# A change to a kernel

A Trainium2 kernel in Tile for eight cores. Each change is traced through the code before it is run; then its result is given, and at the end why.

## The inputs

From the reference program:

~~~python
D_MODEL = 1024
BATCH = 1
SEQ = 512
DEPTH = 1
GRID_W = 64
CTX_LEN = 256
N_MOD = 6
NORM_EPS = 1e-6
FOURIER_GROUPS = 4
FOURIER_GROUP_DIM = 64
FOURIER_WIDTH = FOURIER_GROUPS * FOURIER_GROUP_DIM
DIFF_HEADS = 6
DIFF_HEAD_DIM = 64
DIFF_VALUE_DIM = 2 * DIFF_HEAD_DIM
DIFF_QK_WIDTH = DIFF_HEADS * 2 * DIFF_HEAD_DIM
DIFF_V_WIDTH = DIFF_HEADS * DIFF_VALUE_DIM
IN_WIDTH = FOURIER_WIDTH + 2 * DIFF_QK_WIDTH + DIFF_V_WIDTH
MIX_WIDTH = FOURIER_WIDTH + DIFF_V_WIDTH
QUERY_BLOCK = 128
ROPE_BASE = 10000.0
ROPE_AXIS_DIM = DIFF_HEAD_DIM // 2
N_EXPERTS = 64
TOP_K = 8
N_EXPERT_GROUPS = 8
TOP_K_GROUPS = 4
D_EXPERT = 256
ROUTED_SCALE = 2.5
EXPERT_BLOCK = 128
kernel_name = "hybrid_fourier_diffattn_moe_dit"
_drawn_inputs = setup_float32
def setup_float32(seed: int = 0) -> dict:
    key = jax.random.key(0)
    ks = jax.random.split(key, 26)
    def nrm(k, shape, scale):
        return jax.random.normal(k, shape, jnp.float32) * scale
    def gain(k, shape):
        return 1.0 + 0.1 * jax.random.normal(k, shape, jnp.float32)
    d = D_MODEL
    return {
        "x": nrm(ks[0], (BATCH, SEQ, d), 1.0),
        "c": nrm(ks[1], (BATCH, d), 1.0),
        "ctx": nrm(ks[2], (BATCH, CTX_LEN, d), 1.0),
        "c_ctx": nrm(ks[3], (d,), 1.0),
        "w_mod": nrm(ks[4], (DEPTH, d, N_MOD * d), d ** -0.5),
        "b_mod": nrm(ks[5], (DEPTH, N_MOD * d), 0.02),
        "g_attn_pre": gain(ks[6], (DEPTH, d)),
        "g_attn_post": gain(ks[7], (DEPTH, d)),
        "w_in": nrm(ks[8], (DEPTH, d, IN_WIDTH), d ** -0.5),
        "w_fourier": nrm(ks[9], (DEPTH, FOURIER_GROUPS, FOURIER_GROUP_DIM, FOURIER_GROUP_DIM), FOURIER_GROUP_DIM ** -0.5),
        "lambda_q1": nrm(ks[10], (DEPTH, DIFF_HEAD_DIM), 0.1),
        "lambda_k1": nrm(ks[11], (DEPTH, DIFF_HEAD_DIM), 0.1),
        "lambda_q2": nrm(ks[12], (DEPTH, DIFF_HEAD_DIM), 0.1),
        "lambda_k2": nrm(ks[13], (DEPTH, DIFF_HEAD_DIM), 0.1),
        "g_subln": gain(ks[14], (DEPTH, DIFF_VALUE_DIM)),
        "w_out": nrm(ks[15], (DEPTH, MIX_WIDTH, d), MIX_WIDTH ** -0.5),
        "g_ffn_pre": gain(ks[16], (DEPTH, d)),
        "g_ffn_post": gain(ks[17], (DEPTH, d)),
        "w_router": nrm(ks[18], (DEPTH, d, N_EXPERTS), d ** -0.5),
        "router_bias": nrm(ks[19], (DEPTH, N_EXPERTS), 0.01),
        "w_gate": nrm(ks[20], (DEPTH, N_EXPERTS, d, D_EXPERT), d ** -0.5),
        "w_up": nrm(ks[21], (DEPTH, N_EXPERTS, d, D_EXPERT), d ** -0.5),
        "w_down": nrm(ks[22], (DEPTH, N_EXPERTS, D_EXPERT, d), D_EXPERT ** -0.5),
        "ws_gate": nrm(ks[23], (DEPTH, d, D_EXPERT), d ** -0.5),
        "ws_up": nrm(ks[24], (DEPTH, d, D_EXPERT), d ** -0.5),
        "ws_down": nrm(ks[25], (DEPTH, D_EXPERT, d), D_EXPERT ** -0.5),
    }
def setup_float32(seed=0):
    import zlib
    import numpy as np
    out = dict(_drawn_inputs(seed))
    spreads = {}
    factors = {}
    for name, (base, spread) in spreads.items():
        noise = np.random.default_rng([zlib.crc32(name.encode()), seed]).standard_normal(out[name].shape)
        drawn = base * np.exp(spread * noise) if base else spread * noise
        out[name] = jnp.asarray(drawn.astype(out[name].dtype))
    for name, factor in factors.items():
        out[name] = (out[name] * factor).astype(out[name].dtype)
    return out
def setup_inputs():
    return {k: jnp.asarray(v).astype(jnp.bfloat16) for k, v in setup_float32(0).items()}
~~~

## The kernel

This version passes the check below. Parts that the changes do not touch are left out, as marked.

~~~python
import numpy as np
from concourse import bass, mybir
F32 = mybir.dt.float32
F16 = mybir.dt.float16
BF = mybir.dt.bfloat16
AL = mybir.AluOpType
AF = mybir.ActivationFunctionType
AX = mybir.AxisListType
# ... lines 9 to 14 stand in the diff
        "c_ctx": (ALL,),
        "w_mod": (None, ALL, None),
    }
def _tables():
    n = np.arange(512)
    ang = 2 * np.pi * ((n[:, None] * n[None, :]) % 512) / 512
    cn, sn = np.cos(ang), np.sin(ang)
    dft = np.stack([cn, sn], 0).reshape(2, 4, 128, 512).transpose(2, 0, 1, 3)
    m = np.arange(64)
    a64 = 2 * np.pi * ((m[:, None] * m[None, :]) % 64) / 64
    nrm = 1.0 / np.sqrt(512 * 64)
    cs64 = np.concatenate([np.cos(a64) * nrm, -np.sin(a64) * nrm], 1)
    row, col = np.repeat(np.arange(8), 64), np.tile(np.arange(64), 8)
    inv = 10000.0 ** (-np.arange(0, 32, 2, dtype=np.float64) / 32)
    cos, sin = np.zeros((128, 512)), np.zeros((128, 512))
    perm = np.zeros((128, 128))
    for p in range(128):
        d = p % 64
        axis, half, f = d // 32, (d % 32) // 16, d % 16
        th = (row if axis == 0 else col) * inv[f]
        cos[p] = np.cos(th)
        sin[p] = np.sin(th) * (-1.0 if half == 0 else 1.0)
        perm[p + 16 if half == 0 else p - 16, p] = 1.0
    consts = np.concatenate([np.eye(128), perm, cos, sin], 1)
    rank = np.zeros((8, 128, 2), np.float32)
    rank[:6, :, 0] = 1.0
    rank[6:, :, 1] = 1.0
    esel = np.zeros((8, 64, 8, 128))
# ... lines 43 to 60 stand in the diff
    def mm(o, l, r, start, stop):
        nc.tensor.matmul(o, l, r, start=start, stop=stop, skip_group_check=True)
    from contextlib import ExitStack
    with ExitStack() as es:
        P = es.enter_context(tc.sbuf_pool(name="keep", bufs=1))
# ... lines 66 to 77 stand in the diff
            inc = cc.remote_dma_broadcast_einops(dst, src, remote_sem=sem[i], **kw)
# ... lines 79 to 87 stand in the diff
        cosT = consts[:, 256:768]
        sinT = consts[:, 768:1280]
        vr = S1.tile([81, 128], BF, name="vr")
        lamt = S1.tile([128, 4, 64], BF, name="lamt")
        wi = S1.tile([128, 4, 8, 128], BF, name="wi")
# ... lines 93 to 99 stand in the diff
        esel = P.tile([64, 8, 128], F16, name="esel")
# ... lines 101 to 107 stand in the diff
            if len(last) >= 4:
                tc.add_manual_dep(d.ins, last[-4].ins.name, mybir.DependencyInfo(
                    mybir.DependencyClass.Sync, mybir.DependencyReason.DATA), reason="pace bulk loads")
            last.append(d)
        def small(o, i):
            nc.gpsimd.dma_start(out=o, in_=i)
        nc.sync.dma_start(out=cT[:, 0:1], in_=ins["c"][0, :].unsqueeze(1))
        nc.sync.dma_start(out=cT[:, 1:2], in_=ins["c_ctx"][:].unsqueeze(1))
        nc.sync.dma_start(out=wmod[:, 0:2048], in_=ins["w_mod"][0, :, 0:2048])
        nc.sync.dma_start(out=consts[:, 0:256], in_=d_consts[:, 0:256])
        for a in range(4):
            bulk(xt[:, a, :], ins["x"][0, a * 128:(a + 1) * 128, :])
        for a in range(2):
            bulk(xt[:, 4 + a, :], ins["ctx"][0, a * 128:(a + 1) * 128, :])
        small(vr[0:48, :], ins["b_mod"][0, :].rearrange("(a p) -> a p", p=128))
        for i, nm in enumerate(["g_attn_pre", "g_attn_post", "g_ffn_pre", "g_ffn_post"]):
            small(vr[48 + 8 * i:56 + 8 * i, :], ins[nm][0, :].rearrange("(a p) -> a p", p=128))
        small(vr[80:81, :], ins["g_subln"][0:1, :])
# ... lines 126 to 131 stand in the diff
                nc.sync.dma_start(out=consts[:, 256:1280], in_=d_consts[:, 256:1280])
            for h in range(2):
                bulk(wi[:, i, 4 * h:4 * h + 4], ins["w_in"][0, 512 * h:512 * h + 512, ds(off, 128)].rearrange("(k p) c -> p k c", p=128))
        nc.sync.dma_start(out=rank[:], in_=d_rank[ds(pid, 1), :, :].rearrange("a p c -> (a p) c"))
        nc.sync.dma_start(out=wf[:], in_=ins["w_fourier"][0, ds(par * 2, 2), :, :].rearrange("g c d -> c g d"))
        nc.sync.dma_start(out=xown[:], in_=ins["x"][0, ds(pid * 64, 64), :])
        bulk(dft[:, 0], d_dft[:, 0])
        bulk(dft[:, 1], d_dft[:, 1])
        bulk(wmod[:, 2048:4096], ins["w_mod"][0, :, 2048:4096])
        bulk(wmod[:, 4096:6144], ins["w_mod"][0, :, 4096:6144])
        for r in range(8):
            row = (256 + 128 * r) if r < 6 else 128 * (r - 6)
            bulk(wo[:, r, :], ins["w_out"][0, row:row + 128, :])
        nc.sync.dma_start(out=wr[:], in_=ins["w_router"][0].rearrange("(k p) e -> p k e", p=128))
        nc.sync.dma_start(out=esel[:], in_=d_esel[ds(pid, 1), :, :, :].rearrange("a e j m -> (a e) j m"))
        for i, nm in enumerate(["ws_gate", "ws_up"]):
            for h in range(2):
                bulk(wsg[:, i, 4 * h:4 * h + 4], ins[nm][0, 512 * h:512 * h + 512].rearrange("(k p) f -> p k f", p=128))
        for h in range(2):
            bulk(wsd[:, h, :], ins["ws_down"][0, 128 * h:128 * h + 128, :])
# ... lines 152 to 163 stand in the diff
        nc.vector.tensor_copy(identb[:], ident)
        four = S1.tile([128, 512], F32, name="four")
        b2 = S1.tile([128, 256], F16, name="b2")
        nc.gpsimd.memset(b2[:], 0.0)
        epst = P.tile([128, 1], F32, name="epst")
        nc.gpsimd.memset(epst[:], EPS)
        nc.scalar.preload_act_table_set("natural_log_exp_and_others")
        def sigm(dst, src):
            nc.scalar.activation(dst, src, AF.Exp, scale=-1.0)
            nc.vector.tensor_scalar(dst, dst, 1.0e30, 1.0, AL.min, AL.add)
            nc.vector.reciprocal(dst, dst)
# ... lines 175 to 180 stand in the diff
        ax = P.tile([128, 8], F32, name="ax")
        ac = P.tile([128, 8], F32, name="ac")
        gm2 = P.tile([128, 8], F32, name="gm2")
        a2 = P.tile([128, 8], F32, name="a2")
        gm5 = P.tile([128, 8], F32, name="gm5")
        gsub = P.tile([128, 1], F32, name="gsub")
        xT = P.tile([128, 8, 64], F32, name="xT")
        lam = P.tile([128, 1], F32, name="lam")
        send = S1.tile([128, 512], F16, name="send")
        with tc.psum_pool(name="ps1", bufs=1) as PS, tc.sbuf_pool(name="w1", bufs=1) as W:
            th = W.tile([128, 2], F32, name="th")
            sigm(th[:], cT[:])
            sl16 = P.tile([128, 2], F16, name="sl16")
            nc.vector.tensor_tensor(sl16[:], th[:], cT[:], AL.mult)
            pm = PS.tile([128, 512], F32, name="pm", tag="m", bufs=2)
            for j in range(16):
                mm(pm[:, 2 * j:2 * j + 2], wmod[:, j * 128:(j + 1) * 128], sl16[:], True, True)
            msend = S1.tile([128, 32], F32, name="msend")
            nc.vector.tensor_copy(msend[:], pm[:, 0:32])
            bcast(mrecv[:], msend[:], 0, repeat="R p f -> S p R f")
            pv = PS.tile([128, 1024], BF, name="pv", tag="m", bufs=2)
            nc.tensor.transpose(pv[:, 0:81], vr[:], identb[0:81, 0:81])
            nc.vector.tensor_copy(vcol[:], pv[:, 0:81])
            lp = W.tile([128, 2, 64], F32, name="lp")
            nc.vector.tensor_tensor(lp[:], lamt[:, 0:4:2, :], lamt[:, 1:4:2, :], AL.mult)
            ls = W.tile([128, 2], F32, name="ls")
            nc.vector.reduce_sum(ls[:], lp[:], axis=AX.X)
            le = W.tile([128, 2], F32, name="le")
            nc.scalar.activation(le[:], ls[:], AF.Exp)
            lm = W.tile([128, 1], F32, name="lm")
# ... lines 211 to 217 stand in the diff
                junk = W.tile([128, 1024], BF, name="junk", bufs=2)
                if i % 2 == 0:
                    nc.scalar.activation(junk[:], xt[:, i, :], AF.Square, accum_out=ss[:, i:i + 1])
                else:
                    nc.vector.scalar_tensor_tensor(junk[:], xt[:, i, :], 1.0, xt[:, i, :], AL.mult, AL.mult, accum_out=ss[:, i:i + 1])
                rs = W.tile([128, 1], F32, name="rs")
                powm(rs[:], ss[:, i:i + 1], 1024.0)
                xn = W.tile([128, 1024], F16, name="xn", bufs=2)
                nc.vector.tensor_scalar(xn[:], xt[:, i, :], rs[:], None, AL.mult)
                pt = PS.tile([128, 8, 128], F16, name="pt", tag="t", bufs=2)
                for k in range(8):
                    nc.tensor.transpose(pt[:, k, :], xn[:, k * 128:(k + 1) * 128], ident)
                if i % 2 == 0:
                    nc.vector.tensor_copy(xnT[:, :, i * 128:(i + 1) * 128], pt[:])
                else:
                    nc.scalar.copy(xnT[:, :, i * 128:(i + 1) * 128], pt[:])
            pxo = PS.tile([128, 8, 128], BF, name="pxo", tag="t", bufs=2)
            for k in range(8):
                nc.tensor.transpose(pxo[:, k, 0:64], xown[:, k * 128:(k + 1) * 128], identb[0:64, 0:64])
            nc.vector.tensor_copy(xT[:], pxo[:, :, 0:64])
            ms = W.tile([128, 16, 2], F32, name="ms")
            nc.vector.reduce_sum(ms[:].rearrange("p j v -> p (j v)"), mrecv[:].rearrange("p r f -> p f r"), axis=AX.X)
            nc.vector.tensor_tensor(modx[:, 0:16], ms[:, :, 0], vcol[:, 0:16], AL.add)
            nc.vector.tensor_tensor(modc[:, 0:16], ms[:, :, 1], vcol[:, 0:16], AL.add)
            nc.vector.scalar_tensor_tensor(ax[:], modx[:, 8:16], 1.0, vcol[:, 48:56], AL.add, AL.mult)
            nc.vector.scalar_tensor_tensor(ac[:], modc[:, 8:16], 1.0, vcol[:, 48:56], AL.add, AL.mult)
            for k in range(8):
                nc.vector.tensor_scalar(hT[:, k, 0:512], xnT[:, k, 0:512], ax[:, k:k + 1], modx[:, k:k + 1], AL.mult, AL.add)
                if k % 2 == 0:
                    nc.vector.tensor_scalar(hT[:, k, 512:768], xnT[:, k, 512:768], ac[:, k:k + 1], modc[:, k:k + 1], AL.mult, AL.add)
                else:
                    nc.scalar.activation(hT[:, k, 512:768], xnT[:, k, 512:768], AF.Identity, scale=ac[:, k:k + 1], bias=modc[:, k:k + 1])
            KT = S1.tile([128, 768], F16, name="KT")
            QT = S1.tile([128, 512], F16, name="QT")
            V = S1.tile([128, 6, 128], F16, name="V")
            for wi_i, dst in ((0, QT), (1, KT)):
                pq = PS.tile([128, 512], F32, name="pq", tag="m", bufs=2)
                for k in range(8):
                    mm(pq[:], wi[:, wi_i, k, :], hT[:, k, 0:512], k == 0, k == 7)
                qs = W.tile([128, 512], F16, name="qs")
                nc.scalar.copy(qs[:], pq[:])
                pp = PS.tile([128, 1024], F32, name="pp", tag="s", bufs=2)
                mm(pp[:, 0:512], perm, qs[:], True, True)
                t1 = W.tile([128, 512], F16, name="t1")
                nc.vector.tensor_tensor(t1[:], qs[:], cosT, AL.mult)
                t2 = W.tile([128, 512], F16, name="t2")
                nc.vector.tensor_tensor(t2[:], pp[:, 0:512], sinT, AL.mult)
                nc.vector.tensor_tensor(dst[:, 0:512], t1[:], t2[:], AL.add)
            pk = PS.tile([128, 512], F32, name="pk", tag="m", bufs=2)
            for k in range(8):
                mm(pk[:, 0:256], wi[:, 1, k, :], hT[:, k, 512:768], k == 0, k == 7)
            nc.scalar.copy(KT[:, 512:768], pk[:, 0:256])
            for h, (t0, t1_) in enumerate(((0, 4), (4, 6))):
                pvv = PS.tile([128, 4, 128], F32, name="pvv", tag="m", bufs=2)
                for t in range(t0, t1_):
                    for k in range(8):
                        mm(pvv[:, t - t0, :], hT[:, k, t * 128:(t + 1) * 128], wi[:, 2, k, :], k == 0, k == 7)
                nc.scalar.copy(V[:, t0:t1_, :], pvv[:, 0:t1_ - t0, :])
            po = PS.tile([128, 512], F32, name="po", tag="m", bufs=2)
            for qb in range(4):
                Pn = []
                for m in range(2):
                    ps = PS.tile([128, 1024], F32, name="ps", tag="s", bufs=2)
                    lo, hi = 64 * m, 64 * m + 64
                    mm(ps[:, 0:512], QT[lo:hi, qb * 128:(qb + 1) * 128], KT[lo:hi, 0:512], True, True)
                    mm(ps[:, 512:768], QT[lo:hi, qb * 128:(qb + 1) * 128], KT[lo:hi, 512:768], True, True)
                    mx = W.tile([128, 1], F32, name=f"mx{m}", bufs=2)
                    nc.vector.reduce_max(mx[:], ps[:, 0:768], axis=AX.X)
                    nb = W.tile([128, 1], F32, name=f"nb{m}", bufs=2)
                    nc.vector.tensor_scalar(nb[:], mx[:], -0.125, None, AL.mult)
                    pe = W.tile([128, 768], F16, name=f"pe{m}", bufs=2)
                    l = W.tile([128, 1], F32, name=f"l{m}", bufs=2)
                    nc.scalar.activation(pe[:], ps[:, 0:768], AF.Exp, bias=nb[:], scale=0.125, accum_out=l[:])
                    rl = W.tile([128, 1], F32, name=f"rl{m}", bufs=2)
                    nc.vector.reciprocal(rl[:], l[:])
                    pn = W.tile([128, 768], F16, name=f"pn{m}", bufs=2)
                    if m == 0:
                        nc.vector.tensor_scalar(pn[:], pe[:], rl[:], None, AL.mult)
# ... lines 296 to 299 left out
                nc.vector.tensor_tensor(A[:], Pn[0][:], Pn[1][:], AL.add)
                pt2 = PS.tile([128, 8, 128], F16, name="pt2", tag="t", bufs=2)
                for kt in range(6):
                    nc.tensor.transpose(pt2[:, kt, :], A[:, kt * 128:(kt + 1) * 128], ident)
                AT = W.tile([128, 6, 128], F16, name="AT", bufs=2)
                nc.scalar.copy(AT[:], pt2[:, 0:6, :])
                for kt in range(6):
                    mm(po[:, qb * 128:(qb + 1) * 128], V[:, kt, :], AT[:, kt, :], kt == 0, kt == 5)
            pf = PS.tile([128, 512], F32, name="pf", tag="m", bufs=2)
            for k in range(8):
                mm(pf[:], wi[:, 3, k, :], hT[:, k, 0:512], k == 0, k == 7)
            fT = W.tile([128, 512], F16, name="fT")
            nc.scalar.copy(fT[:], pf[:])
            pb = PS.tile([128, 512], F32, name="pb", tag="m", bufs=2)
            for g in range(2):
                for cs in range(2):
                    mm(pb[64 * g:64 * g + 64, cs * 64:cs * 64 + 64], cs64[:, cs * 64:cs * 64 + 64], wf[:, g, :], True, True)
# ... lines 317 to 320 left out
            Gt = W.tile([128, 4, 256], F16, name="Gt")
            for h in range(2):
                pg_ = PS.tile([128, 2, 256], F32, name="pg_", tag="m", bufs=2)
                for t in range(2):
                    mm(pg_[:, t, :], fT[:, (2 * h + t) * 128:(2 * h + t + 1) * 128], b2[:], True, True)
                nc.scalar.copy(Gt[:, 2 * h:2 * h + 2, :], pg_[:])
            pfo = PS.tile([128, 512], F32, name="pfo", tag="m", bufs=2)
            for cs in range(2):
                for t in range(4):
                    mm(pfo[:], Gt[:, t, cs * 128:(cs + 1) * 128], dft[:, cs, t, :], cs == 0 and t == 0, cs == 1 and t == 3)
            nc.vector.tensor_scalar(four[:], pfo[:], rank[:, 1:2], None, AL.mult)
            sq = W.tile([128, 512], BF, name="sq")
            nc.scalar.activation(sq[:], po[:], AF.Square)
            pss = PS.tile([128, 1024], F32, name="pss", tag="s", bufs=2)
            mm(pss[:, 0:512], ones[:], sq[:], True, True)
# ... lines 336 to 338 left out
            nc.vector.scalar_tensor_tensor(mix[:], po[:], gsub[:], rso[:], AL.mult, AL.mult)
            nc.vector.tensor_tensor(send[:], mix[:], four[:], AL.add)
            bcast(xrecv[:], send[:].rearrange("p (s f) -> p s f", s=8), 1, rearrange="R p S f -> S p R f")
            pm2 = PS.tile([128, 512], F32, name="pm2", tag="m", bufs=2)
            for j in range(32):
                mm(pm2[:, j:j + 1], wmod[:, (16 + j) * 128:(17 + j) * 128], sl16[:, 0:1], True, True)
            msend2 = P.tile([128, 32], F32, name="msend2")
            nc.vector.tensor_copy(msend2[:], pm2[:, 0:32])
            bcast(mrecv2[:], msend2[:], 2, repeat="R p f -> S p R f")
            ms2 = W.tile([128, 32], F32, name="ms2")
            nc.vector.reduce_sum(ms2[:], mrecv2[:].rearrange("p r f -> p f r"), axis=AX.X)
            nc.vector.tensor_tensor(modx[:, 16:48], ms2[:], vcol[:, 16:48], AL.add)
            nc.vector.tensor_tensor(gm2[:], modx[:, 16:24], vcol[:, 56:64], AL.mult)
            nc.vector.scalar_tensor_tensor(a2[:], modx[:, 32:40], 1.0, vcol[:, 64:72], AL.add, AL.mult)
            nc.vector.tensor_tensor(gm5[:], modx[:, 40:48], vcol[:, 72:80], AL.mult)
            py = PS.tile([128, 8, 64], F32, name="py", tag="m", bufs=2)
            for j in range(8):
                for r in range(8):
                    mm(py[:, j, :], wo[:, r, j * 128:(j + 1) * 128], xrecv[:, r, :], r == 0, r == 7)
            def colb(v):
                return v.unsqueeze(2).to_broadcast([128, 8, 64])
            def rowb(v):
                return v.unsqueeze(1).to_broadcast([128, 8, 64])
            def rstd64(src):
                sqq = W.tile([128, 8, 64], BF, name="sqq")
                nc.scalar.activation(sqq[:], src, AF.Square)
                pr = PS.tile([128, 64], F32, name="pr", tag="t", bufs=2)
                for j in range(8):
                    mm(pr[:], ones[:], sqq[:, j, :], j == 0, j == 7)
                r_ = W.tile([128, 64], F32, name="r_")
                powm(r_[:], pr[:], 1024.0)
                return r_
            r1 = rstd64(py[:])
            x1 = P.tile([128, 8, 64], F32, name="x1")
            u1 = W.tile([128, 8, 64], F32, name="u1")
            nc.vector.tensor_tensor(u1[:], py[:], colb(gm2[:]), AL.mult)
            nc.vector.tensor_tensor(u1[:], u1[:], rowb(r1[:]), AL.mult)
            nc.vector.tensor_tensor(x1[:], u1[:], xT[:], AL.add)
            r2 = rstd64(x1[:])
# ... lines 378 to 389 stand in the diff
            nc.vector.tensor_tensor(sel[:].rearrange("p g e -> p (g e)"), sc[:], rb[:], AL.add)
            g8 = W.tile([64, 8, 8], F32, name="g8")
            for g in range(8):
                nc.vector.max(g8[:, g, :], sel[:, g, :])
            NEG = -1.0e30
            gsx = W.tile([64, 12], F32, name="gsx")
            nc.vector.memset(gsx[:], NEG)
            nc.vector.tensor_tensor(gsx[:, 0:8], g8[:, :, 0], g8[:, :, 1], AL.add)
            t8 = W.tile([64, 8], F32, name="t8")
# ... lines 399 to 403 left out
            nc.vector.tensor_scalar(gpen[:], grep[:, 0:8], -2.0e30, NEG, AL.is_gt, AL.mult)
            msel = W.tile([64, 8, 8], F32, name="msel")
            nc.vector.tensor_tensor(msel[:], sel[:], gpen[:].unsqueeze(2).to_broadcast([64, 8, 8]), AL.add)
# ... lines 407 to 413 left out
            nc.vector.tensor_scalar(rep[:], rep[:], -2.0e30, None, AL.is_lt)
            nc.vector.scalar_tensor_tensor(wts[:], rep[:], 1.0, sc[:], AL.mult, AL.mult, accum_out=wsum[:])
            nc.vector.tensor_scalar(wsum[:], wsum[:], 1e-20, None, AL.add)
            rws = W.tile([64, 1], F32, name="rws")
            nc.vector.reciprocal(rws[:], wsum[:])
            w16 = W.tile([64, 64], F16, name="w16")
            nc.vector.tensor_scalar(w16[:], wts[:], rws[:], 2.5, AL.mult, AL.mult)
            pwt = PS.tile([64, 64], F16, name="pwt", tag="t", bufs=2)
            nc.tensor.transpose(pwt[:], w16[:], ident[0:64, 0:64])
            wT = P.tile([64, 64], F16, name="wT")
            nc.vector.tensor_copy(wT[:], pwt[:])
# ... lines 425 to 478 stand in the diff
                for f in range(2):
# ... lines 480 to 486 stand in the diff
            powm(r3[:], pr[:], 1024.0)
            u = W.tile([128, 8, 64], F32, name="u")
            nc.vector.tensor_tensor(u[:], pf[:], gm5[:].unsqueeze(2).to_broadcast([128, 8, 64]), AL.mult)
# ... lines 490 to 496 stand in the diff
            nc.vector.tensor_copy(osend[:], pot[:].rearrange("p j d -> p (j d)"))
            bcast(orecv[:, :, :].rearrange("r p f -> p r f"), osend[:], 6, repeat="R p f -> S p R f")
            nc.sync.dma_start(out=out[0].rearrange("(r p) d -> r p d", p=64), in_=orecv[:, :, :])
~~~

## The check

Each version is built for the chip and then run in the instruction-level simulator with its race detector on. The run must end, and the outputs must be finite and agree with the reference within bounds. A version can fail by a data race, a semaphore race, a deadlock, NaN or inf, wrong values, a read of memory that it has not written, or a refusal by the build. The simulator fills memory that was never written with NaN and refuses most reads of bytes that still belong to an earlier tile. Tile gives a tile its slot at its first write; tiles of one tag take their slots in the order in which the code first writes them, while other ready work may be reordered; a deadlock over slots is found when the kernel is built. The race detector takes semaphore waits and drains, with what follows from them, as order. Queue order serves between TensorE's matmuls and transposes, except in the row-tile case below; on another engine it does not order a compute instruction's write after an earlier compute instruction's read, whatever the distance. It also counts as data races, when nothing orders them, two engines on one PSUM bank and 32-partition quadrant, reads included; two matmuls from different row tiles of one tiling mode into one bank and quadrant; and two Pool instructions in which different Q7 cores both read or both write the same 16 partitions, the cores being counted from each operand's start partition. A wait on an engine's compute instruction covers its earlier compute instructions. Most reads of SBUF or PSUM bytes last written under another tensor's name are refused, padding included.

## Change 1, to the kernel above

~~~diff
--- before.py
+++ after.py
@@ -9,6 +9,8 @@
 ALL = ("core_a", "core_b", "hbm")
 G8 = [list(range(8))]
 EPS = 1e-6
+X = 4
+NB = 8 + X
 def input_shard_spec():
     return {
         "c": (None, ALL),
@@ -43,18 +45,26 @@
     for r in range(8):
         for j in range(8):
             esel[r, j * 8 + r, j, :] = 1.0
+    kc = np.zeros((128, 201))
+    q = np.arange(128)
+    k = np.arange(64)
+    kc[:, 0:128] = q[:, None] % 16 == q[None, :] % 16
+    kc[:, 128:136] = q[:, None] // 16 == np.arange(8)[None, :]
+    kc[0:64, 136:200] = (k[:, None] % 8 == k[None, :] % 8) & (k[:, None] < k[None, :])
+    kc[0:64, 200] = k // 8
     return (consts.astype(np.float16), dft.astype(np.float16), cs64.astype(np.float16),
-            rank, esel.astype(np.float16))
+            rank, esel.astype(np.float16), kc.astype(np.float16))
 def kernel(tc, ins, outs):
     nc = tc.nc
     out = outs[0]
     pid = nc.partition_id()
-    t_consts, t_dft, t_cs64, t_rank, t_esel = _tables()
+    t_consts, t_dft, t_cs64, t_rank, t_esel, t_kc = _tables()
     d_consts = nc.inline_tensor(t_consts, name="k_consts")
     d_dft = nc.inline_tensor(t_dft, name="k_dft")
     d_cs = nc.inline_tensor(t_cs64, name="k_cs")
     d_rank = nc.inline_tensor(t_rank, name="k_rank")
     d_esel = nc.inline_tensor(t_esel, name="k_esel")
+    d_kc = nc.inline_tensor(t_kc, name="k_kc")
     hd = pid % 6
     par = pid % 2
     ds = bass.ds
@@ -66,12 +76,12 @@
         mrecv = P.tile([128, 8, 32], F32, name="mrecv")
         mrecv2 = P.tile([128, 8, 32], F32, name="mrecv2")
         xrecv = P.tile([128, 8, 64], F16, name="xrecv")
-        hall = P.tile([128, 8, 8, 64], F16, name="hall")
+        hall = P.tile([128, 8, 64, 8], BF, name="hall")
         wall = P.tile([64, 8, 64], F16, name="wall")
         yrecv = P.tile([128, 8, 8, 64], BF, name="yrecv")
         orecv = nc.dram_tensor("orecv", [8, 64, 1024], BF)
         cc = es.enter_context(tc.collective(
-            replica_groups=G8, sems=7,
+            replica_groups=G8, sems=8,
             shared_outs=[mrecv[:], mrecv2[:], xrecv[:], hall[:], wall[:], yrecv[:], orecv[:, :, :]]))
         sem = list(cc.sems)
         def bcast(dst, src, i, **kw):
@@ -79,9 +89,11 @@
             cc.wait_inc(sem[i], inc, acquire=[dst])
         es1 = ExitStack()
         S1 = es1.enter_context(tc.sbuf_pool(name="s1", bufs=1))
+        wg = P.tile([128, 8, 2, 8, 256], BF, name="wg")
+        over = wg[:, 4:8].rearrange("p e i k f -> p (e i k f)")
         cT = P.tile([128, 2], BF, name="cT")
         wmod = S1.tile([128, 6144], BF, name="wmod")
-        xt = S1.tile([128, 6, 1024], BF, name="xt")
+        xt = over[:, 0:6144].rearrange("p (a d) -> p a d", a=6)
         consts = S1.tile([128, 1280], F16, name="consts")
         ident = consts[:, 0:128]
         perm = consts[:, 128:256]
@@ -93,7 +105,7 @@
         rank = S1.tile([128, 2], F32, name="rank")
         wf = S1.tile([64, 2, 64], BF, name="wf")
         cs64 = S1.tile([64, 128], F16, name="cs64")
-        dft = S1.tile([128, 2, 4, 512], F16, name="dft")
+        dft = over[:, 12288:16384].bitcast(F16).rearrange("p (c t n) -> p c t n", c=2, t=4)
         xown = S1.tile([64, 1024], BF, name="xown")
         wr = P.tile([128, 8, 64], BF, name="wr")
         rb = P.tile([64, 64], BF, name="rb")
@@ -101,7 +113,6 @@
         wo = S1.tile([128, 8, 1024], BF, name="wo")
         wsg = P.tile([128, 2, 8, 256], BF, name="wsg")
         wsd = P.tile([128, 2, 1024], BF, name="wsd")
-        wg0 = P.tile([128, 4, 2, 8, 256], BF, name="wg0")
         last = []
         def bulk(o, i):
             d = nc.sync.dma_start(out=o, in_=i)
@@ -126,6 +137,8 @@
         for i, nm in enumerate(["lambda_q1", "lambda_k1", "lambda_q2", "lambda_k2"]):
             small(lamt[:, i, :], ins[nm][0, :].partition_broadcast(128))
         small(cs64[:], d_cs[:, :])
+        kc = P.tile([128, 201], F16, name="kc")
+        small(kc[:], d_kc[:, :])
         small(rb[:], ins["router_bias"][0, :].partition_broadcast(64))
         for i, off in ((1, hd * 128 + 1024), (0, hd * 128 + 256), (2, hd * 128 + 1792), (3, par * 128)):
             if i == 2:
@@ -152,12 +165,12 @@
         def load_wg(t, e):
             for i, nm in enumerate(["w_gate", "w_up"]):
                 for h in range(2):
-                    bulk(t[:, e % 4, i, 4 * h:4 * h + 4], ins[nm][0, ds(pid + e * 8, 1), 512 * h:512 * h + 512, :].rearrange("a (k p) f -> p (a k) f", p=128))
+                    bulk(t[:, e, i, 4 * h:4 * h + 4], ins[nm][0, ds(pid + e * 8, 1), 512 * h:512 * h + 512, :].rearrange("a (k p) f -> p (a k) f", p=128))
         def load_wd(t, e):
             for h in range(2):
                 bulk(t[:, e, h], ins["w_down"][0, ds(pid + e * 8, 1), 128 * h:128 * h + 128, :].rearrange("a p d -> p (a d)"))
         for e in range(4):
-            load_wg(wg0, e)
+            load_wg(wg, e)
         ones = P.tile([128, 128], BF, name="ones")
         nc.gpsimd.memset(ones[:], 1.0)
         identb = P.tile([128, 128], BF, name="identb")
@@ -175,6 +188,13 @@
         def powm(dst, src, mean_n):
             nc.scalar.activation(dst, src, AF.Ln, scale=1.0 / mean_n, bias=epst[:])
             nc.scalar.activation(dst, dst, AF.Exp, scale=-0.5)
+        iotaX = P.tile([64, X], F32, name="iotaX")
+        nc.gpsimd.iota(iotaX[:], [[1, X]], base=0, channel_multiplier=0, allow_small_or_imprecise_dtypes=True)
+        slotp = P.tile([128, NB], F32, name="slotp")
+        nc.gpsimd.iota(slotp[:, 0:8], [[0, 8]], base=1, channel_multiplier=1, allow_small_or_imprecise_dtypes=True)
+        nc.gpsimd.iota(slotp[:, 8:NB], [[128, X]], base=129, channel_multiplier=1, allow_small_or_imprecise_dtypes=True)
+        slotn = P.tile([128, NB], F32, name="slotn")
+        nc.gpsimd.tensor_scalar(slotn[:, 0:8], slotp[:, 0:8], -1.0, 0.5, AL.mult, AL.add)
         modx = P.tile([128, 48], F32, name="modx")
         modc = P.tile([128, 16], F32, name="modc")
         vcol = P.tile([128, 81], F32, name="vcol")
@@ -211,7 +231,7 @@
             nc.vector.tensor_tensor(lm[:], le[:, 1:2], le[:, 0:1], AL.subtract)
             nc.vector.tensor_scalar(lam[:], lm[:], -0.2, None, AL.add)
             nc.vector.tensor_scalar(gsub[:], vcol[:, 80:81], rank[:, 0:1], 0.8, AL.mult, AL.mult)
-            xnT = S1.tile([128, 8, 768], F16, name="xnT")
+            xnT = over[:, 6144:12288].bitcast(F16).rearrange("p (k n) -> p k n", k=8)
             hT = xnT
             ss = P.tile([128, 6], F32, name="ss")
             for i in range(6):
@@ -378,12 +398,14 @@
             u2 = W.tile([128, 8, 64], F32, name="u2")
             nc.vector.tensor_tensor(u2[:], x1[:], colb(a2[:]), AL.mult)
             nc.vector.tensor_tensor(u2[:], u2[:], rowb(r2[:]), AL.mult)
-            h2 = P.tile([128, 8, 64], F16, name="h2")
-            nc.vector.tensor_tensor(h2[:], u2[:], colb(modx[:, 24:32]), AL.add)
-            bcast(hall[:], h2[:], 3, repeat="R p j t -> S p R j t")
+            h2 = P.tile([128, 64, 8], F16, name="h2")
+            nc.vector.tensor_tensor(h2[:].rearrange("p t j -> p j t"), u2[:], colb(modx[:, 24:32]), AL.add)
+            h2b = P.tile([128, 64, 8], BF, name="h2b")
+            nc.scalar.copy(h2b[:], h2[:])
+            bcast(hall[:], h2b[:], 3, repeat="R p t j -> S p R t j")
             pl = PS.tile([64, 64], F32, name="pl", tag="t", bufs=2)
             for j in range(8):
-                mm(pl[:], h2[:, j, :], wr[:, j, :], j == 0, j == 7)
+                mm(pl[:], h2[:, :, j], wr[:, j, :], j == 0, j == 7)
             sc = W.tile([64, 64], F32, name="sc")
             sigm(sc[:], pl[:])
             sel = W.tile([64, 8, 8], F32, name="sel")
@@ -425,54 +447,179 @@
             bcast(wall[:], wT[:], 4, repeat="R e t -> S e R t")
         es1.close()
         S2 = es.enter_context(tc.sbuf_pool(name="s2", bufs=1, reuse_waits="tile"))
-        wg1 = S2.tile([128, 4, 2, 8, 256], BF, name="wg1")
         wd = S2.tile([128, 8, 2, 1024], BF, name="wd")
         for e in range(4, 8):
-            load_wg(wg1, e)
-        for e in range(8):
-            load_wd(wd, e)
+            load_wg(wg, e)
+            load_wd(wd, 2 * e - 8)
+            load_wd(wd, 2 * e - 7)
+        outS = S2.tile([128, NB, 1024], BF, name="outS")
+        selT = S2.tile([128, NB, 512], BF, name="selT")
         ysend = S2.tile([128, 8, 8, 64], BF, name="ysend")
-        with tc.psum_pool(name="ps2", bufs=1) as PS, tc.sbuf_pool(name="w2", bufs=2) as W:
+        PE = mybir.EngineType.PE
+        T = nc.tensor
+        wflat = wall[:].rearrange("e r t -> e (r t)")
+        hflat = hall[:].rearrange("p r t j -> p (r t) j")
+        row = P.tile([1, 32], mybir.dt.int32, name="row")
+        RX, RN, RW, RT = 8, 8 + X, 8 + 2 * X, 8 + 3 * X
+        with tc.psum_pool(name="psm", bufs=1) as PS, tc.sbuf_pool(name="wm", bufs=2) as W:
+            pgu = [PS.tile([128, 2, 2, 128], F32, name=f"pgu{i}") for i in range(2)]
+            pg = [t[:, 0] for t in pgu]
+            pu = [t[:, 1] for t in pgu]
+            for i in range(2):
+                nc.vector.memset(pgu[i][:], 0.0)
             sact = P.tile([128, 2, 64], BF, name="sact")
             for f in range(2):
-                pgs = PS.tile([128, 64], F32, name="pgs", tag="d", bufs=2)
-                pus = PS.tile([128, 64], F32, name="pus", tag="d", bufs=2)
                 for k in range(8):
-                    mm(pgs[:], wsg[:, 0, k, f * 128:(f + 1) * 128], h2[:, k, :], k == 0, k == 7)
+                    mm(pg[0][:, f, 0:64], wsg[:, 0, k, f * 128:(f + 1) * 128], h2b[:, :, k], k == 0, k == 7)
                 for k in range(8):
-                    mm(pus[:], wsg[:, 1, k, f * 128:(f + 1) * 128], h2[:, k, :], k == 0, k == 7)
-                ssg = W.tile([128, 64], F32, name="ssg")
-                nc.scalar.activation(ssg[:], pgs[:], AF.Silu)
-                nc.vector.tensor_tensor(sact[:, f, :], ssg[:], pus[:], AL.mult)
-            act = S2.tile([128, 16, 512], BF, name="act")
-            wflat = wall[:].rearrange("e r t -> e (r t)")
+                    mm(pu[0][:, f, 0:64], wsg[:, 1, k, f * 128:(f + 1) * 128], h2b[:, :, k], k == 0, k == 7)
+            ssg = W.tile([128, 2, 64], F32, name="ssg", bufs=1)
+            nc.scalar.activation(ssg[:], pg[0][:, :, 0:64], AF.Silu)
+            nc.vector.tensor_tensor(sact[:], ssg[:], pu[0][:, :, 0:64], AL.mult)
+            mask = W.tile([64, 512], F16, name="mask", bufs=1)
+            nc.vector.tensor_scalar(mask[:], wflat, 0.0, None, AL.is_gt)
+            cum = W.tile([64, 512], F16, name="cum", bufs=1)
+            nc.vector.tensor_tensor_scan(cum[:], mask[:], mask[:], 0.0, AL.add, AL.max)
+            n16 = cum[:, 511:512]
+            own = W.tile([64, 2], F16, name="own", bufs=1)
+            own32 = W.tile([64, 1], F32, name="own32", bufs=1)
+            nc.vector.reduce_sum(own32[:], esel[:, :, 0], axis=AX.X)
+            nc.vector.tensor_copy(own[:, 0:1], own32[:])
+            nc.vector.tensor_tensor(own[:, 1:2], own32[:], kc[0:64, 200:201], AL.mult)
+            qq = W.tile([64, 3], F32, name="qq", bufs=1)
+            for i in range(3):
+                nc.vector.tensor_scalar(qq[:, i:i + 1], n16, 128.0 * (i + 1), None, AL.is_gt)
+            q32 = W.tile([64, 1], F32, name="q32", bufs=1)
+            nc.vector.reduce_sum(q32[:], qq[:], axis=AX.X)
+            q16 = W.tile([64, 1], F16, name="q16", bufs=1)
+            nc.vector.tensor_copy(q16[:], q32[:])
+            pr8 = PS.tile([128, 64], F32, name="pr8")
+            mm(pr8[0:64, 0:1], kc[0:64, 136:200], q16[:], True, True)
+            cst = W.tile([64, 2], F32, name="cst", bufs=1)
+            nc.vector.tensor_copy(cst[:, 0:1], pr8[0:64, 0:1])
+            nc.vector.tensor_tensor(cst[:, 1:2], cst[:, 0:1], q32[:], AL.add)
+            c16 = W.tile([64, 1], F16, name="c16", bufs=1)
+            nc.vector.tensor_copy(c16[:], cst[:, 0:1])
+            oh = W.tile([64, X], F32, name="oh", bufs=1)
+            nc.vector.tensor_scalar(oh[:], iotaX[:], cst[:, 1:2], own32[:], AL.is_lt, AL.mult)
+            oh16 = W.tile([64, X], F16, name="oh16", bufs=1)
+            nc.vector.scalar_tensor_tensor(oh16[:], iotaX[:], cst[:, 0:1], oh[:], AL.is_ge, AL.mult)
+            Ex = W.tile([64, X, 128], F16, name="Ex", bufs=1)
+            nc.vector.tensor_copy(Ex[:], oh16[:].unsqueeze(2).to_broadcast([64, X, 128]))
+            mm(pr8[0:1, 8:16], n16, esel[:, :, 0], True, True)
+            mm(pr8[0:1, 16:16 + X], own[:, 1:2], oh16[:], True, True)
+            mm(pr8[0:1, 24:24 + X], ones[0:64, 0:1], oh16[:], True, True)
+            mm(pr8[0:1, 32:33], q16[:], own[:, 0:1], True, True)
+            for x in range(X):
+                mm(pr8[:, 40 + x:41 + x], Ex[:, x, :], c16[:], True, True)
+            nc.vector.tensor_scalar(row[:, 0:8], pr8[0:1, 8:16], 128.0, 1.0, AL.min, AL.max)
+            nc.vector.tensor_copy(row[:, RX:RX + X], pr8[0:1, 16:16 + X])
+            nc.vector.tensor_scalar(row[:, RN:RN + X], pr8[0:1, 24:24 + X], 127.0, 1.0, AL.mult, AL.add)
+            nc.vector.tensor_scalar(row[:, RW:RW + X], pr8[0:1, 24:24 + X], 511.0, 1.0, AL.mult, AL.add)
+            nc.vector.tensor_copy(row[:, RT:RT + 1], pr8[0:1, 32:33])
+            nc.vector.scalar_tensor_tensor(slotp[:, 8:NB], pr8[:, 40:40 + X], -128.0, slotp[:, 8:NB], AL.mult, AL.add)
+            nc.vector.tensor_scalar(slotn[:, 8:NB], slotp[:, 8:NB], -1.0, 0.5, AL.mult, AL.add)
+            def load(a, n, lo, hi, why):
+                return nc.values_load_multi_w_load_instructions(row[0:1, a:a + n], engines=(PE,), min_val=lo, max_val=hi, skip_runtime_bounds_check_because=why)[1]
+            def gather(b):
+                lhs = esel[:, b, :] if b < 8 else Ex[:, b - 8, :]
+                pbc = PS.tile([128, 512], F32, name="pbc", tag="b", bufs=2)
+                mm(pbc[:], lhs, cum[:], True, True)
+                jk = W.tile([128, 512], BF, name="jk", bufs=1)
+                sgn = W.tile([128, 1], F32, name="sgn")
+                nc.scalar.activation(jk[:], pbc[:], AF.Sign, bias=slotn[:, b:b + 1], accum_out=sgn[:])
+                sg16 = W.tile([128, 8], F16, name="sg16")
+                nc.vector.tensor_scalar(sg16[:], kc[:, 128:136], sgn[:], None, AL.mult)
+                mm(pr8[:, 48:56], kc[:, 0:128], sg16[:], True, True)
+                ixf = W.tile([128, 8], F32, name="ixf")
+                nc.vector.tensor_scalar(ixf[:], pr8[:, 48:56], -510.0, -4.0, AL.max, AL.mult)
+                ixu = W.tile([128, 8], mybir.dt.uint16, name="ixu")
+                nc.vector.tensor_scalar(ixu[:], ixf[:], 2048.0, None, AL.add)
+                hG = W.tile([128, 128, 8], BF, name="hG", bufs=4)
+                nc.gpsimd.indirect_copy(hG[:], hflat, ixu[:], i_know_this_is_slow=True)
+                pwb = PS.tile([128, 512], F32, name="pwb", tag="w", bufs=1)
+                mm(pwb[:], lhs, wflat, True, True)
+                wbs = W.tile([128, 512], BF, name="wbs", bufs=1)
+                nc.scalar.copy(wbs[:], pwb[:])
+                nc.vector.scalar_tensor_tensor(selT[:, b, :], pbc[:], slotp[:, b:b + 1], wbs[:], AL.is_equal, AL.mult)
+                return hG
+            vN = load(0, 8, 1, 128, "clamped to 1..128 above")
+            vX = load(RX, X, 0, 7, "a local expert number, or 0 where unused")
+            vM = load(RN, X, 1, 128, "either 1 or 128")
             for e in range(8):
-                pw = PS.tile([128, 512], F32, name="pw", tag="w", bufs=2)
-                mm(pw[:], esel[:, e, :], wflat, True, True)
-                wB = W.tile([128, 512], BF, name="wB")
-                nc.vector.tensor_copy(wB[:], pw[:])
+                T.move_shape([T.shape_register(2 * e), T.shape_register(2 * e + 1)], [[(1, vN[e])], [(8, vN[e])]])
+            for x in range(X):
+                T.move_shape([T.shape_register(16 + 2 * x), T.shape_register(17 + 2 * x)], [[(1, vM[x])], [(8, vM[x])]])
+            for b in range(NB):
+                hG = gather(b)
+                r1, r8 = T.shape_register(2 * b), T.shape_register(2 * b + 1)
                 for f in range(2):
-                    pg = PS.tile([128, 512], F32, name="pg", tag="g", bufs=2)
-                    pu = PS.tile([128, 512], F32, name="pu", tag="u", bufs=2)
-                    for i, pp in ((0, pg), (1, pu)):
+                    for i, pp in ((0, pg[b % 2]), (1, pu[b % 2])):
                         for k in range(8):
-                            mm(pp[:].rearrange("p (r t) -> p r t", r=8), (wg0, wg1)[e // 4][:, e % 4, i, k, f * 128:(f + 1) * 128], hall[:, :, k, :], k == 0, k == 7)
-                    sg = W.tile([128, 512], BF, name="sg")
-                    nc.scalar.activation(sg[:], pg[:], AF.Silu)
-                    sw = W.tile([128, 512], BF, name="sw")
-                    nc.vector.tensor_tensor(sw[:], sg[:], wB[:], AL.mult)
-                    nc.vector.tensor_tensor(act[:, 2 * e + f, :], sw[:], pu[:], AL.mult)
+                            if b < 8:
+                                lw = wg[:, b, i, k, f * 128:(f + 1) * 128]
+                            else:
+                                lw = wg[:, ds(vX[b - 8], 1), i, k, f * 128:(f + 1) * 128].rearrange("p a c -> p (a c)")
+                            mm(pp[:, f, :].shape_from_register(r1), lw, hG[:, :, k].shape_from_register(r8), k == 0, k == 7)
+                sg = W.tile([128, 2, 128], BF, name="sg")
+                nc.scalar.activation(sg[:], pg[b % 2][:], AF.Silu)
+                at = W.tile([128, 2, 128], BF, name="at")
+                nc.vector.tensor_tensor(at[:], sg[:], pu[b % 2][:], AL.mult)
+                for h in range(2):
+                    pd = PS.tile([128, 512], F32, name="pd", tag="d", bufs=2)
+                    for f in range(2):
+                        if b < 8:
+                            rw = wd[:, b, f, h * 512:(h + 1) * 512]
+                        else:
+                            rw = wd[:, ds(vX[b - 8], 1), f, h * 512:(h + 1) * 512].rearrange("p a c -> p (a c)")
+                        mm(pd[:], at[:, f, :], rw, f == 0, f == 1)
+                    (nc.scalar.copy if h else nc.vector.tensor_copy)(outS[:, b, h * 512:(h + 1) * 512], pd[:])
+        S_all = nc.values_load(row[0:1, RT:RT + 1], min_val=0, max_val=24, skip_runtime_bounds_check_because="at most three further blocks for each of eight experts")
+        with tc.If(S_all > X):
+            with tc.psum_pool(name="ps4", bufs=1) as PS, tc.sbuf_pool(name="w4", bufs=1) as W:
+                act = outS[:, 4:12, :].rearrange("p b (c t) -> p (b c) t", c=2)
+                for e in range(8):
+                    pw = PS.tile([128, 512], F32, name="pw", tag="w", bufs=2)
+                    mm(pw[:], esel[:, e, :], wflat, True, True)
+                    wB = W.tile([128, 512], BF, name="wB")
+                    nc.vector.tensor_copy(wB[:], pw[:])
+                    for f in range(2):
+                        pg = PS.tile([128, 512], F32, name="pg", tag="g", bufs=2)
+                        pu = PS.tile([128, 512], F32, name="pu", tag="u", bufs=2)
+                        for i, pp in ((0, pg), (1, pu)):
+                            for k in range(8):
+                                mm(pp[:], wg[:, e, i, k, f * 128:(f + 1) * 128], hflat[:, :, k], k == 0, k == 7)
+                        sg = W.tile([128, 512], BF, name="sg")
+                        nc.scalar.activation(sg[:], pg[:], AF.Silu)
+                        nc.vector.tensor_tensor(sg[:], sg[:], wB[:], AL.mult)
+                        nc.vector.tensor_tensor(act[:, 2 * e + f, :], sg[:], pu[:], AL.mult)
+                nc.vector.memset(selT[:], 0.0)
+                for b in range(4):
+                    nc.vector.tensor_copy(selT[:, b, b * 128:(b + 1) * 128], identb[:])
+                    for h in range(2):
+                        pd = PS.tile([128, 512], F32, name="pd", tag="d", bufs=2)
+                        for ef in range(16):
+                            mm(pd[:], act[:, ef, b * 128:(b + 1) * 128], wd[:, ef // 2, ef % 2, h * 512:(h + 1) * 512], ef == 0, ef == 15)
+                        nc.vector.tensor_copy(outS[:, b, h * 512:(h + 1) * 512], pd[:])
+        with tc.psum_pool(name="ps3", bufs=1) as PS, tc.sbuf_pool(name="w3", bufs=2) as W:
+            vW = load(RW, X, 1, 512, "either 1 or 512")
+            for x in range(X):
+                T.move_shape([T.shape_register(24 + x)], [[(1, vW[x])]])
             for j in range(8):
-                pd = PS.tile([128, 512], F32, name="pd", tag="d", bufs=2)
-                for ef in range(16):
-                    mm(pd[:], wd[:, ef // 2, ef % 2, j * 128:(j + 1) * 128], act[:, ef, :], ef == 0, ef == 15)
-                src = pd[:].rearrange("p (s t) -> p s t", s=8)
-                if j % 2 == 0:
-                    nc.vector.tensor_copy(ysend[:, :, j, :], src)
-                else:
-                    nc.scalar.copy(ysend[:, :, j, :], src)
-            bcast(yrecv[:], ysend[:], 5, rearrange="R p S j t -> S p R j t")
-            pf = PS.tile([128, 8, 64], F32, name="pf", tag="g", bufs=2)
+                py = PS.tile([128, 512], F32, name="py", tag="y", bufs=2)
+                for b in range(NB):
+                    lo = outS[:, b, j * 128:(j + 1) * 128]
+                    if b < 8:
+                        mm(py[:], lo, selT[:, b, :], b == 0, False)
+                    else:
+                        r = T.shape_register(16 + b)
+                        mm(py[:].shape_from_register(r), lo, selT[:, b, :].shape_from_register(r), False, b == NB - 1)
+                src = py[:].rearrange("p (s t) -> p s t", s=8)
+                (nc.scalar.copy if j % 2 else nc.vector.tensor_copy)(ysend[:, :, j, :], src)
+                if j == 3:
+                    bcast(yrecv[:, :, 0:4, :], ysend[:, :, 0:4, :], 5, rearrange="R p S j t -> S p R j t")
+            bcast(yrecv[:, :, 4:8, :], ysend[:, :, 4:8, :], 7, rearrange="R p S j t -> S p R j t")
+            pf = PS.tile([128, 8, 64], F32, name="pf", tag="t", bufs=2)
             for r in range(8):
                 mm(pf[:].rearrange("p j t -> p (j t)"), identb[:], yrecv[:, r].rearrange("p j t -> p (j t)"), r == 0, False)
             for j in range(8):
@@ -480,7 +627,7 @@
                     mm(pf[:, j, :], wsd[:, f, j * 128:(j + 1) * 128], sact[:, f, :], False, j == 7 and f == 1)
             sqq = W.tile([128, 8, 64], BF, name="sqq")
             nc.scalar.activation(sqq[:], pf[:], AF.Square)
-            pr = PS.tile([128, 64], F32, name="pr", tag="d", bufs=2)
+            pr = PS.tile([128, 64], F32, name="pr", tag="y", bufs=2)
             for j in range(8):
                 mm(pr[:], ones[:], sqq[:, j, :], j == 0, j == 7)
             r3 = W.tile([128, 64], F32, name="r3")
@@ -490,7 +637,7 @@
             nc.vector.tensor_tensor(u[:], u[:], r3[:].unsqueeze(1).to_broadcast([128, 8, 64]), AL.mult)
             ob = W.tile([128, 8, 64], BF, name="ob")
             nc.vector.tensor_tensor(ob[:], u[:], x1[:], AL.add)
-            pot = PS.tile([64, 8, 128], BF, name="pot", tag="w", bufs=2)
+            pot = PS.tile([64, 8, 128], BF, name="pot", tag="y", bufs=2)
             for j in range(8):
                 nc.tensor.transpose(pot[:, j, :], ob[:, j, :], identb[:])
             osend = P.tile([64, 1024], BF, name="osend")
~~~

### Trace

1. Hunks in order.
 - Constants `X = 4`, `NB = 12`, and a table `kc` [128,201].
 - `hall` becomes BF [128,8,64,8], and `sems` goes from 7 to 8.
 - `wg` (8 experts) moves into `keep`. `xt`, `xnT` and `dft` become views of `wg[:, 4:8]`, and `wg0`/`wg1` go.
 - `kc` is loaded, and `load_wg` indexes `e` instead of `e % 4`.
 - `iotaX`, `slotp` and `slotn` are built on Pool.
 - `h2` is transposed to [128,64,8], and `h2b` (BF) is broadcast.
 - Pool `psm` does routing, gathers and 12 blocks. An `If` holds a dense fallback (`ps4`). `ps3` combines, with two half broadcasts on semaphores 5 and 7.
 - PSUM tags of `pf`, `pr` and `pot` change.

2. Aliasing. `wg[:, 4:8]` has 4·2·8·256 = 16384 BF elements per partition. `xt` takes 0:6144 (6·1024), `xnT` takes 6144:12288 (8·768 two-byte elements), and `dft` takes 12288:16384 (2·4·512). They are disjoint and exactly full. Could a load of experts 4..7 overwrite live data? `load_wg(wg, e)` for 4..7 comes after `es1.close()`. The views belong to the tile `wg`, so its access history makes those DMAs wait for the `hT` and `dft` readers. The first four loads touch only `wg[:, 0:4]`. The tensor name is the same, so no foreign-name read arises. The sync queue waits there only on earlier compute, so no cycle forms.

3. SBUF in the first phase, bytes per partition.
 - `keep`: six receive buffers 20480, `wg` 65536, `wsg`/`wsd` 12288, `esel` 2048, `wr` and `rb` 1152, the rest (`xT`, `x1`, `osend`, `h2`, `h2b`, `kc` and small ones) about 10880. Total about 112400.
 - - `s1`: `wo` 16384, `wmod` 12288, `wi` 8192, and the others (`consts`, `four`, `xown`, `KT`, `QT`, `V`, `send` and small ones) 13728. Total about 50600.
 - `w1`: about 47000, with left-out lines estimated.
 - Sum about 210000 against 208 KiB = 212992. The Trainium skill's SBUF page gives that usable size as approximate.
 The change moves 32 KiB from `s1` to `keep` and adds about 1.7 KiB (`h2b` 1024, `kc` 416, small ones). It fits by a small margin that unseen lines leave inexact.

4. SBUF in the second phase. `wd` 32768 + `outS` 24576 + `selT` 12288 + `ysend` 8192 = 77824. With `keep` this is about 190200. `wm`: `hG` 4·2048 = 8192, `mask`, `cum`, `Ex`, `jk`, `wbs` at 1024 each, `sg` and `at` 1024 each, `ssg` 512, small ones about 600. Total about 16500, so about 206700, which fits.

5. PSUM. `psm`: `pgu0`, `pgu1`, `pr8`, two `b`, one `w`, two `d`, which is 8 banks. `ps4`: 2+2+2+2 = 8. `ps3`: two `y` and two `t`. All fit.

6. Routing arithmetic. `mask` is 0/1. The scan computes max(mask + state, mask), an inclusive count up to 512, exact in fp16. `own32` sums `esel[e, :, 0]`, giving 1 for this rank's experts. `q32` counts thresholds 128, 256, 384 passed. `kc[k,e]` with k%8==e%8 and k<e sums the `q` of earlier experts of the same rank, so `cst` is [start, end). `oh16` marks x in [start, end) for owned experts. `row` gets min(n,128) at least 1, the local number, 1 or 128, 1 or 512, and S. The offsets 8, 12, 16 and 20 lie within 32.

7. Slots. For b<8, `slotp` = p+1. For block 8+x it is 129 + 128x + p − 128·start. With start 0 and x=1 it is 257+p, correct for the second extra block. `slotn` = 0.5 − slot. Columns 0:8 are written by Pool and 8:12 by VectorE after `slotp` is updated, before the gather reads them. Both parts have writers.

8. Gather, b=0. `pbc` = cum broadcast. Sign(cum − slot + 0.5) summed over 512 tokens is 512 − 2C, where C is the index of the slot's token. The matmul with `kc[:, 0:128]` gives partition p column c the value of slot 16c + p%16, so each 16-partition group holds all 128 indices. max(…, −510)·(−4)+2048 = 8C. Ends: C=0 gives 0, an absent slot gives 4088. The largest run is 4088..4095 within 4096 elements of `hflat`. Is the index an element offset? The factor 8 and the clamp at 4088 agree with that. The Trainium skill does not say how this instruction scales its index, so this remains a residual risk.

9. Unused slots. Does stale data become NaN? `nc.vector.memset(pgu[i][:], 0.0)` covers all columns of both banks. Later blocks write only vN columns (vM in the extra blocks), with stale ones finite, and `at` stays finite. `selT` is `(pbc == slotp) * wbs`: no count equals an absent slot. A token that merely repeats a count has weight 0. An unused extra block has `Ex` zero, so `pbc` = 0 never equals a slot of at least 129. That block contributes zero to column 0 only.

10. Accumulate bits. `pg` and `pu`, f=0 and f=1 share one bank. Each group of eight finishes before the next `start`. The PSUM page says that clears bits, not data, so finished groups keep their values. Output and moving columns use the same count for k=0..7: steps 1 and 8 for registers 2b and 2b+1. In `ps3`, b=0 starts all 512 columns and b=8..11 add to a prefix. Registers 16+b = 24..27 match `24 + x`.

11. Bank conflicts. ScalarE reads `pg` and VectorE reads `pu` of one bank: the VectorE multiply needs `sg`, so it follows. `pbc`: ScalarE's Sign and VectorE's `is_equal` both read it, and the bank tracker serializes the two reads. The write to bank b%2 two blocks later is serialized by the bank tracker. New small matmuls into `pr8` use K=64 or 128, all from partition 0, so no second row position arises.

12. Operand legality. Pool touches `hall`, `ixu`, `hG` and `slotp`, all SBUF and all from partition 0. `sg16` has one fp32 pointer scalar, and `oh` has two of the same dtype. No VectorE instruction reads two PSUM tensors (`pbc` with SBUF `wbs`, `pr8` with SBUF `slotp`). Reductions write fp32 (`own32`, `q32`) and are then copied to fp16. The scan output is fp16 directly; whether a builder check covers it is not shown by the printed lines, another residual risk.

13. Fallback. `act` views `outS[:, 4:12]` as 16×512. `outS[:, 0:4]` is then written separately, `selT` is zeroed and given identities in blocks 0..3, and the remaining blocks are finite times zero. Both branches leave every byte of `outS` and `selT` written. `S_all` is at most 3·8 = 24.

14. Broadcasts. Semaphores 0..7 are each used once: 5 for j 0:4, 7 for j 4:8, 6 for the output. The first half leaves after its four columns are copied, and the rest of `ysend` is disjoint. `pf` reads `yrecv[:, r]` after both acquires. `hall` is first read after its acquire on semaphore 3.

15. Weighing. No step reached a fault. Remaining risks are the index unit of `indirect_copy`, the fp16 scan, the narrow SBUF margin of step 3, and the tracking of shape registers. The riskiest new access is the gather from `hflat`. It is bounded by `AL.max, AL.mult` with −510 and −4, which keeps every start at or below 4088. Forecast: it passes.

Verdict before the run: it passes the check (chance of passing: 73 in 100).

### Result

The version passed the check.

## Why change 1 passed

A near version deadlocked:

~~~text
concourse.bass_interp.DeadlockException: Deadlock detected!
Tile pwb_1200 (needed by I-1201, InstMatmult from kernel.py::72) is waiting for a slot of tag 'b' of pool 'psm' (bufs=1); all of that tag's slots are held by pbc_1186.
If the tiles on a line above must be live at the same time, raise bufs= for their tag or give some of them another tag.
Core 0, ins I-1203, InstTensorCopy from kernel.py::543 deadlocked waiting for instruction I-1201, InstMatmult from kernel.py::72 to complete in instruction I-1203
Core 0, ins I-1204, InstTensorScalarPtr from kernel.py::544 deadlocked waiting for instruction I-1203, InstTensorCopy from kernel.py::543 to complete in instruction I-1204
[cut]
~~~

From that version to this one:

~~~diff
--- before.py
+++ after.py
@@ -463,9 +463,9 @@
         RX, RN, RW, RT = 8, 8 + X, 8 + 2 * X, 8 + 3 * X
         with tc.psum_pool(name="psm", bufs=1) as PS, tc.sbuf_pool(name="wm", bufs=2) as W:
-            pg = [PS.tile([128, 2, 128], F32, name=f"pg{i}") for i in range(2)]
-            pu = [PS.tile([128, 2, 128], F32, name=f"pu{i}") for i in range(2)]
+            pgu = [PS.tile([128, 2, 2, 128], F32, name=f"pgu{i}") for i in range(2)]
+            pg = [t[:, 0] for t in pgu]
+            pu = [t[:, 1] for t in pgu]
             for i in range(2):
-                nc.vector.memset(pg[i][:], 0.0)
-                nc.vector.memset(pu[i][:], 0.0)
+                nc.vector.memset(pgu[i][:], 0.0)
             sact = P.tile([128, 2, 64], BF, name="sact")
             for f in range(2):
@@ -524,5 +524,5 @@
             def gather(b):
                 lhs = esel[:, b, :] if b < 8 else Ex[:, b - 8, :]
-                pbc = PS.tile([128, 512], F32, name="pbc", tag="b", bufs=1)
+                pbc = PS.tile([128, 512], F32, name="pbc", tag="b", bufs=2)
                 mm(pbc[:], lhs, cum[:], True, True)
                 jk = W.tile([128, 512], BF, name="jk", bufs=1)
@@ -538,5 +538,5 @@
                 hG = W.tile([128, 128, 8], BF, name="hG", bufs=4)
                 nc.gpsimd.indirect_copy(hG[:], hflat, ixu[:], i_know_this_is_slow=True)
-                pwb = PS.tile([128, 512], F32, name="pwb", tag="b", bufs=1)
+                pwb = PS.tile([128, 512], F32, name="pwb", tag="w", bufs=1)
                 mm(pwb[:], lhs, wflat, True, True)
                 wbs = W.tile([128, 512], BF, name="wbs", bufs=1)
~~~

The easiest place to break was slot lifetime in `gather`. `pbc` has a late reader, `nc.vector.scalar_tensor_tensor(selT[:, b, :], pbc[:], ..., wbs[:], ...)`, and that instruction also needs `wbs`, copied from `pwb`. So `pbc` and `pwb` must be live together.

In the near version both carried `tag="b", bufs=1`. The message says so: pwb_1200, needed by matmul I-1201, waits for the slot held by pbc_1186. Copy I-1203 (likely `wbs`) waits for I-1201, and I-1204 (likely the `is_equal` step) waits for I-1203. Only that last reader can free `pbc`, so the wait closes on itself in the first block that gathers. The rule comes from the message: tiles of one tag that must be live together need enough slots or separate tags.

Here `tag="w", bufs=1` on `pwb` breaks the cycle, and `tag="b", bufs=2` gives `pbc` a second slot.

The banks come from `pgu`. The near version used 4 + 1 + 1 + 2 = 8. The passing one uses 2 (`pgu`) + 1 (`pr8`) + 2 (`b`) + 1 (`w`) + 2 (`d`) = 8. Keeping four separate `pg`/`pu` tiles with the new tags would need 10 of the 8 banks that the Trainium skill's PSUM page gives (not run).

On a chip. No chip run of this version is shown, and a pass in the simulator leaves that open.

The trace in hindsight. The forecast was right. Step 2 says too much with "only on earlier compute": `bulk` also makes each load wait for the bulk load four before it, but that load is earlier too, so its conclusion stands. Step 12's list of what Pool touches leaves out `iotaX` and `slotn`, which are also in SBUF from partition 0. Step 5 counted 8 banks for `psm` but did not ask which tiles are live together, so the near version's risk stayed unexamined. Step 11 came closest, ordering the two reads of `pbc`, but left `pwb` out. Steps 8 to 10 decided the arithmetic: 8C indices, zero weights, matching registers. The result settles, for the simulator only, the `indirect_copy` index unit, the fp16 scan and the shape registers. It also shows that the SBUF fits, which step 3 estimated partly from left-out lines. Step 8 rested on a guess about the index unit.

To carry over. When a change adds PSUM tiles under shared tags, count not only banks but also which tiles one later instruction needs at once. A tile kept for a reader that depends on a second tile of the same single-slot tag deadlocks the build.
